# A change to a kernel

A Trainium2 kernel in Tile. Each change is traced through the code before it is run; then its result is given, and at the end why.

## The inputs

From the reference program:

~~~python
D_MODEL = 1024
BATCH = 1
SEQ = 512
DEPTH = 1
MIX_WIDTH = D_MODEL
ATTN_WIDTH = D_MODEL // 2
CONV_WIDTH = MIX_WIDTH - ATTN_WIDTH
HEAD_DIM = 64
N_HEADS = ATTN_WIDTH // HEAD_DIM
ROT_DIM = HEAD_DIM // 4
ROPE_THETA = 500000.0
MOBA_BLOCK = 256
MOBA_TOP_K = 3
Q_CHUNK = 64
CONV_WIDTH_K = 31
D_FF = 4 * D_MODEL
EPS = 1e-6
IN_COLS = 3 * ATTN_WIDTH + 2 * CONV_WIDTH
kernel_name = "hybrid_moba_conformer_parallel_heads"
_drawn_inputs = setup_inputs
def setup_inputs(seed: int = 0) -> dict:
    key = jax.random.key(seed)
    ks = jax.random.split(key, 16)
    f32 = jnp.float32
    L = DEPTH
    nrm = lambda k, shape, fan: jax.random.normal(k, shape, f32) * fan ** -0.5
    return {
        "x": jax.random.normal(ks[0], (BATCH, SEQ, D_MODEL), f32),
        "g_mix_norm": 1.0 + 0.02 * jax.random.normal(ks[1], (L, D_MODEL), f32),
        "w_in": nrm(ks[2], (L, D_MODEL, IN_COLS), D_MODEL),
        "b_glu": 0.02 * jax.random.normal(ks[3], (L, 2 * CONV_WIDTH), f32),
        "w_dw": nrm(ks[4], (L, CONV_WIDTH_K, 1, CONV_WIDTH), CONV_WIDTH_K),
        "b_dw": 0.02 * jax.random.normal(ks[5], (L, CONV_WIDTH), f32),
        "g_conv_ln": 1.0 + 0.02 * jax.random.normal(ks[6], (L, CONV_WIDTH), f32),
        "b_conv_ln": 0.02 * jax.random.normal(ks[7], (L, CONV_WIDTH), f32),
        "w_out": nrm(ks[8], (L, MIX_WIDTH, D_MODEL), MIX_WIDTH),
        "g_mlp_norm": 1.0 + 0.02 * jax.random.normal(ks[9], (L, D_MODEL), f32),
        "w_mlp_in": nrm(ks[10], (L, D_MODEL, D_FF), D_MODEL),
        "w_mlp_out": nrm(ks[11], (L, D_FF, D_MODEL), D_FF),
        "g_final": 1.0 + 0.02 * jax.random.normal(ks[12], (D_MODEL,), f32),
    }
def setup_inputs(seed=0):
    import zlib
    import numpy as np
    out = dict(_drawn_inputs(seed))
    spreads = {}
    factors = {'g_mix_norm': 5.251,
     'b_glu': 17.136,
     'b_dw': 13.095,
     'g_conv_ln': 58.118,
     'b_conv_ln': 22.66,
     'g_mlp_norm': 10.697,
     'g_final': 23.416}
    for name, (base, spread) in spreads.items():
        noise = np.random.default_rng([zlib.crc32(name.encode()), seed]).standard_normal(out[name].shape)
        drawn = base * np.exp(spread * noise) if base else spread * noise
        out[name] = __import__('jax').numpy.asarray(drawn.astype(out[name].dtype))
    for name, factor in factors.items():
        out[name] = (out[name] * factor).astype(out[name].dtype)
    return out
~~~

## The kernel

This version passes the check below.

~~~python
from collections import deque
from contextlib import ExitStack
import numpy as np
import concourse.bass as bass
import concourse.tile as tile
from concourse import mybir
from concourse._compat import with_exitstack
F32 = mybir.dt.float32
FR = mybir.dt.float32r
AF = mybir.ActivationFunctionType
OP = mybir.AluOpType
AX = mybir.AxisListType
P = 128
D = 1024
S = 512
NT = S // P
KD = D // P
AW = 512
CW = 512
NH = 8
HD = 64
HALF = 8
DFF = 4096
TAPS = 31
EPS = 1e-6
MASKED = -(2.0 ** 127)
POOL_BLOCKS = (0, 2)
CHUNK = 8
LAG = 3
PSTEP = 384
PCOLS = 1664
WARM = 24
C_BG = 0
C_BDW = 8
C_GLN = 12
C_BLN = 16
C_WDW = 20
C_COS = C_WDW + 4 * TAPS
C_SIN = C_COS + NT * HALF
C_G = C_SIN + NT * HALF
C_END = C_G + KD
@with_exitstack
def hybrid_layer(ctx: ExitStack, tc: tile.TileContext, x, pack, w_in, w_out, g_mlp, w1, w2, g_fin, out):
    nc = tc.nc
    perm = ctx.enter_context(tc.tile_pool(name="perm", bufs=1))
    psum = ctx.enter_context(tc.tile_pool(name="psum", bufs=8, space=bass.MemoryType.PSUM))
    ctx.enter_context(tc.manual_schedule())
    def acc(name):
        return psum.tile([P, 512], F32, tag="ps", name=name)
    def bank(name):
        return psum.tile([P, 512], F32, tag="ps", name=name)
    def f32(ap):
        return ap.bitcast(F32)
    def stat(name):
        return perm.tile([P, 1], F32, tag="st", name=name, bufs=32)
    def colblock(w, c):
        return w[:, c * P:(c + 1) * P].rearrange("(a p) b -> p a b", p=P)
    def rowpair(w, k, c0):
        return w[k * P:(k + 2) * P, c0:c0 + 512].rearrange("(a p) b -> p a b", p=P)
    srcs = []
    for i in range(4):
        srcs += [colblock(w_in, 16 + i), colblock(w_in, 12 + i)]
    for w in range(3):
        srcs += [rowpair(w_in, k, w * AW) for k in range(0, KD, 2)]
    for k0 in (0, 4):
        for hf in range(2):
            srcs += [rowpair(w_out, k, hf * 512) for k in (k0, k0 + 2)]
    for c in range(DFF // P // CHUNK):
        srcs += [colblock(w1, c * CHUNK + b) for b in range(CHUNK)]
        for hf in range(2):
            srcs += [rowpair(w2, c * CHUNK + k, hf * 512) for k in range(0, CHUNK, 2)]
    raws, parts = {}, {}
    RAW, SPL = 4, 3
    def load_unit():
        n = len(raws)
        if n < len(srcs):
            raw = perm.tile([P, 1024], F32, tag="raw", name=f"raw{n}", bufs=RAW)
            nc.sync.dma_start(raw.rearrange("p (a b) -> p a b", a=srcs[n].shape[1]), srcs[n])
            raws[n] = raw
    def split_unit(hi_eng=None):
        n = len(parts)
        if n < len(srcs):
            hi = perm.tile([P, 1024], FR, tag="wh", name=f"wh{n}", bufs=SPL)
            lo = perm.tile([P, 1024], FR, tag="wl", name=f"wl{n}", bufs=SPL)
            if hi_eng is nc.vector:
                nc.vector.tensor_copy(hi, raws[n])
            else:
                nc.scalar.copy(hi, raws[n])
            nc.vector.tensor_sub(lo, raws[n], f32(hi))
            a = srcs[n].shape[1]
            parts[n] = (hi.rearrange("p (a b) -> p a b", a=a), lo.rearrange("p (a b) -> p a b", a=a))
            load_unit()
    def resident_unit(hi, lo):
        n = len(parts)
        raw = raws[n].rearrange("p (a b) -> p a b", a=srcs[n].shape[1])
        nc.scalar.copy(hi, raw)
        nc.vector.tensor_sub(lo, raw, f32(hi))
        parts[n] = None
        nunit[0] += 1
        load_unit()
    nunit = [0]
    def unit(ahead=2):
        n = nunit[0]
        nunit[0] += 1
        while len(parts) < min(n + 1 + ahead, len(srcs)):
            split_unit()
        return parts[n]
    bgq = {"dve": deque(), "pool": deque()}
    credit = {"dve": 0.0, "pool": 0.0}
    share = {"dve": 0.6, "pool": 0.97}
    def background(us):
        for e, q in bgq.items():
            credit[e] += us * share[e]
            while q and credit[e] >= q[0][0]:
                cost, fn = q.popleft()
                credit[e] -= cost
                fn()
            if not q:
                credit[e] = min(credit[e], 0.0)
    def mm3(ps, sh, sl, mh, ml, first, last):
        nc.tensor.matmul(ps, sh, mh, start=first, stop=False)
        nc.tensor.matmul(ps, sh, ml, start=False, stop=False)
        nc.tensor.matmul(ps, sl, mh, start=False, stop=last)
        background(3 * mh.shape[-1] / 2400)
    xt = [perm.tile([P, D], F32, tag="x", name=f"x{t}", bufs=NT) for t in range(NT)]
    pk = perm.tile([P, C_END], F32, name="pk")
    for t in range(2):
        nc.sync.dma_start(xt[t], x[t * P:(t + 1) * P, :])
    nc.sync.dma_start(pk, pack)
    load_unit()
    load_unit()
    for t in range(2, NT):
        nc.sync.dma_start(xt[t], x[t * P:(t + 1) * P, :])
    load_unit()
    load_unit()
    mhalf = perm.tile([P, 1], F32, name="mhalf")
    nc.gpsimd.memset(mhalf, -0.5)
    ident = perm.tile([P, P], F32, name="ident")
    nc.gpsimd.memset(ident, 1.0)
    nc.gpsimd.affine_select(ident, ident, pattern=[[-1, P]], base=0, channel_multiplier=1,
                            compare_op=OP.is_equal, fill=0.0)
    warm = bank("warm")
    for _ in range(WARM):
        nc.tensor.transpose(warm[:, 0:P], ident, ident)
    identr = perm.tile([P, P], FR, name="identr")
    nc.vector.tensor_copy(identr, ident)
    maskf = perm.tile([P, P], F32, name="maskf")
    nc.gpsimd.memset(maskf, 0.0)
    nc.gpsimd.affine_select(maskf, maskf, pattern=[[-1, P]], base=0, channel_multiplier=1,
                            compare_op=OP.is_ge, fill=MASKED)
    maskr = perm.tile([P, P], FR, name="maskr")
    nc.vector.tensor_copy(maskr, maskf)
    def rsqrt_of(ssq, scale, add, name):
        ms = stat(f"ms_{name}")
        nc.gpsimd.tensor_scalar(ms, ssq, scale, add, op0=OP.mult, op1=OP.add)
        r = stat(f"r_{name}")
        nc.gpsimd.tensor_tensor(r, ms, mhalf, op=OP.pow)
        return r
    phA = ExitStack()
    pa = phA.enter_context(tc.tile_pool(name="pa", bufs=1))
    xh = perm.tile([P, KD, S], FR, tag="xh", name="xh")
    xl = perm.tile([P, KD, S], FR, tag="xl", name="xl")
    def norm1(t):
        xn = pa.tile([P, D], F32, tag="ptah", name=f"xn{t}", bufs=2)
        ssq = stat(f"ssq{t}")
        nc.scalar.activation(xn, xt[t], AF.Square, accum_out=ssq)
        r = rsqrt_of(ssq, 1.0 / D, EPS, f"n1{t}")
        nc.vector.tensor_scalar(xn, xt[t], r, None, op0=OP.mult)
        return xn
    KORD = (0, 2, 4, 6, 1, 3, 5, 7)
    def transpose_half(xns, hf):
        banks = [acc(f"tx{hf}{b}") for b in range(4)]
        for s in range(2):
            for c in KORD:
                nc.tensor.transpose(banks[c // 2][:, (c % 2) * 256 + s * P:(c % 2) * 256 + (s + 1) * P],
                                    xns[s][:, c * P:(c + 1) * P], ident)
        for c in KORD:
            tp = banks[c // 2][:, (c % 2) * 256:(c % 2 + 1) * 256]
            g = pk[:, C_G + c:C_G + c + 1]
            h, l = xh[:, c, hf * 256:(hf + 1) * 256], xl[:, c, hf * 256:(hf + 1) * 256]
            nc.scalar.activation(h, tp, AF.Copy, scale=g)
            nc.vector.scalar_tensor_tensor(l, tp, g, f32(h), op0=OP.mult, op1=OP.subtract)
    def block(ps, w, mh, ml, cols=slice(0, S)):
        for n, k in enumerate(KORD):
            mm3(ps[:, cols], w[0][:, k], w[1][:, k], mh[:, k, cols], ml[:, k, cols], n == 0, n == KD - 1)
    H0, H1 = slice(0, S // 2), slice(S // 2, S)
    xns = [norm1(0), norm1(1)]
    split_unit()
    transpose_half(xns, 0)
    split_unit()
    xns = [norm1(2), norm1(3)]
    hins, accs = {}, {}
    def wtap(i, j):
        c = C_WDW + i * TAPS + j
        return pk[:, c:c + 1]
    def conv_dve(i, j):
        if j == 0:
            nc.vector.tensor_scalar(accs[i], hins[i][:, 0:S], wtap(i, 0), pk[:, C_BDW + i:C_BDW + i + 1],
                                    op0=OP.mult, op1=OP.add)
        else:
            nc.vector.scalar_tensor_tensor(accs[i], hins[i][:, j:j + S], wtap(i, j), accs[i],
                                           op0=OP.mult, op1=OP.add)
    def conv_pool(i, j):
        if j == 0:
            nc.gpsimd.tensor_scalar(accs[i], hins[i][:, 0:S], wtap(i, 0), pk[:, C_BDW + i:C_BDW + i + 1],
                                    op0=OP.mult, op1=OP.add)
        else:
            tmp = pa.tile([P, S], F32, tag="ctmp", name=f"ct{i}_{j}", bufs=3)
            nc.scalar.activation(tmp, hins[i][:, j:j + S], AF.Copy, scale=wtap(i, j))
            nc.gpsimd.tensor_tensor(accs[i], accs[i], tmp, op=OP.add)
    def glu(i, zg, za):
        sg = pa.tile([P, S], F32, tag="sg", name=f"sg{i}", bufs=1)
        nc.scalar.activation(sg, zg, AF.Sigmoid, bias=pk[:, C_BG + 4 + i:C_BG + 5 + i])
        hin = pa.tile([P, TAPS - 1 + S], F32, tag="hin", name=f"hin{i}", bufs=4)
        nc.gpsimd.memset(hin[:, 0:TAPS - 1], 0.0)
        nc.vector.scalar_tensor_tensor(hin[:, TAPS - 1:], za, pk[:, C_BG + i:C_BG + i + 1], sg,
                                       op0=OP.add, op1=OP.mult)
        hins[i] = hin
        accs[i] = pa.tile([P, S], F32, tag="acc", name=f"acc{i}", bufs=4)
        e, fn, cost = ("pool", conv_pool, 1.33) if i in POOL_BLOCKS else ("dve", conv_dve, 0.67)
        for j in range(TAPS):
            bgq[e].append((cost, lambda i=i, j=j: fn(i, j)))
    z = [bank(f"u{n}") for n in range(3)]
    w = [unit(0), unit(1)]
    block(z[0], w[0], xh, xl, H0)
    block(z[1], w[1], xh, xl, H0)
    transpose_half(xns, 1)
    w.append(unit(0))
    block(z[2], w[2], xh, xl, H0)
    for n in range(3):
        block(z[n], w[n], xh, xl, H1)
        if n == 1:
            glu(0, z[0], z[1])
            split_unit()
    for n in range(3, 8):
        zn = bank(f"u{n}")
        block(zn, unit(), xh, xl)
        z.append(zn)
        if n % 2:
            glu(n // 2, z[n - 1], z[n])
    qTh = pa.tile([P, 4, S], FR, name="qTh")
    qTl = pa.tile([P, 4, S], FR, name="qTl")
    kTh = pa.tile([P, 4, S], FR, name="kTh")
    kTl = pa.tile([P, 4, S], FR, name="kTl")
    vh = pa.tile([P, NT, AW], FR, name="vh")
    vl = pa.tile([P, NT, AW], FR, name="vl")
    def kmajor(banks, mh, ml, k, w, kk, first, last):
        for t in range(NT):
            ts = slice(t * P, (t + 1) * P)
            mm3(banks[t], mh[:, k, ts], ml[:, k, ts], w[0][:, kk], w[1][:, kk], first, last)
    def rope(nm, t, ps):
        qf = pa.tile([P, AW], F32, tag="pr", name=f"{nm}f{t}", bufs=LAG + 1)
        nc.scalar.activation(qf, ps, AF.Copy, scale=HD ** -0.5 if nm == "q" else 1.0)
        qv = qf.rearrange("p (h d) -> p h d", h=NH)
        cos = pk[:, C_COS + t * HALF:C_COS + (t + 1) * HALF].unsqueeze(1).to_broadcast([P, NH, HALF])
        sin = pk[:, C_SIN + t * HALF:C_SIN + (t + 1) * HALF].unsqueeze(1).to_broadcast([P, NH, HALF])
        rt = pa.tile([P, 4, NH, HALF], F32, tag="rope", name=f"rp{nm}{t}", bufs=1)
        x1, x2 = qv[:, :, 0:HALF], qv[:, :, HALF:2 * HALF]
        nc.vector.tensor_tensor(rt[:, 0], x1, cos, op=OP.mult)
        nc.vector.tensor_tensor(rt[:, 1], x2, sin, op=OP.mult)
        nc.vector.tensor_tensor(rt[:, 2], x2, cos, op=OP.mult)
        nc.vector.tensor_tensor(rt[:, 3], x1, sin, op=OP.mult)
        nc.vector.tensor_tensor(x1, rt[:, 0], rt[:, 1], op=OP.subtract)
        nc.vector.tensor_tensor(x2, rt[:, 2], rt[:, 3], op=OP.add)
        return qf
    def rope_transpose(nm, t, qf):
        tp = bank(f"tp{nm}{t}")
        for p in range(4):
            nc.tensor.transpose(tp[:, p * P:(p + 1) * P], qf[:, p * P:(p + 1) * P], ident)
        h, l = (qTh, qTl) if nm == "q" else (kTh, kTl)
        tv = tp.rearrange("p (a b) -> p a b", a=4)
        hs, ls = h[:, :, t * P:(t + 1) * P], l[:, :, t * P:(t + 1) * P]
        nc.scalar.copy(hs, tv)
        nc.vector.tensor_sub(ls, tv, f32(hs))
    def project(nm, late):
        banks = [acc(f"{nm}{t}") for t in range(NT)]
        for kp in range(0, KD, 2):
            w = unit()
            for kk in range(2):
                kmajor(banks, xh, xl, kp + kk, w, kk, kp + kk == 0, kp + kk == KD - 1)
                if late:
                    late.popleft()()
        return banks
    def roped(nm, banks):
        qfs = [rope(nm, t, banks[t]) for t in range(NT)]
        return deque(lambda t=t: rope_transpose(nm, t, qfs[t]) for t in range(NT))
    share["dve"] = 0.7
    qb = project("q", deque())
    share["dve"] = 0.42
    kb = project("k", roped("q", qb))
    late = roped("k", kb)
    share["dve"] = 0.2
    vb = [acc(f"v{t}") for t in range(NT)]
    for kp in range(0, KD, 2):
        w = unit(1) if kp < 2 else None
        for kk in range(2):
            k = kp + kk
            if kp < 2:
                kmajor(vb, xh, xl, k, w, kk, k == 0, False)
                late.popleft()()
                late.popleft()()
    slots = [(h, qt) for h in range(NH) for qt in range(NT)]
    scored, probs, pT, tps = {}, {}, {}, {}
    def scores(h, qt):
        p, r0 = h // 2, (h % 2) * HD
        rows = slice(r0, r0 + HD)
        n = (qt + 1) * P
        qs = slice(qt * P, (qt + 1) * P)
        sp = bank(f"s{h}{qt}")
        qh, ql = qTh[rows, p, qs], qTl[rows, p, qs]
        kh, kl = kTh[rows, p, 0:n], kTl[rows, p, 0:n]
        nc.tensor.matmul(sp[:, 0:n], qh, kh, start=True, stop=False)
        nc.tensor.matmul(sp[:, 0:n], qh, kl, start=False, stop=False)
        nc.tensor.matmul(sp[:, 0:n], ql, kh, start=False, stop=False)
        nc.tensor.matmul(sp[:, qs], identr, maskr, start=False, stop=True)
        nm = stat(f"nm{h}{qt}")
        scored[h, qt] = sp, nm
    def row_max(h, qt):
        n = (qt + 1) * P
        sp, nm = scored[h, qt]
        nc.vector.tensor_reduce(nm, sp[:, 0:n], AX.X, OP.max, negate=True)
    def exponentials(h, qt):
        n = (qt + 1) * P
        sp, nm = scored.pop((h, qt))
        pr = pa.tile([P, S], F32, tag="pr", name=f"pr{h}{qt}", bufs=LAG + 1)
        sm = stat(f"sm{h}{qt}")
        nc.scalar.activation(pr[:, 0:n], sp[:, 0:n], AF.Exp, bias=nm, accum_out=sm)
        probs[h, qt] = pr, sm
    def normalise(h, qt):
        n = (qt + 1) * P
        pr, sm = probs[h, qt]
        rs = stat(f"rs{h}{qt}")
        nc.vector.reciprocal(rs, sm)
        nc.gpsimd.tensor_scalar(pr[:, 0:n], pr[:, 0:n], rs, 1.0, op0=OP.mult, op1=OP.mult)
    def prob_transpose(h, qt):
        pr, _ = probs.pop((h, qt))
        tp = bank(f"pt{h}{qt}")
        for j in range(qt + 1):
            nc.tensor.transpose(tp[:, j * P:(j + 1) * P], pr[:, j * P:(j + 1) * P], ident)
        tps[h, qt] = tp
    def key_tiles(pt, qt):
        back = 256 if qt == 3 else 0
        c0 = qt * P - back
        v = pt[:, c0:c0 + PSTEP * (qt + 1)].rearrange("p (a b) -> p a b", b=PSTEP)
        return v[:, :, back:back + P]
    def prob_high(h, qt):
        tp = tps[h, qt]
        if qt == 0:
            pT[h] = [pa.tile([P, PCOLS], FR, tag="ptah", name=f"ph{h}", bufs=2),
                     pa.tile([P, PCOLS], FR, tag="ptal", name=f"pl{h}", bufs=2)]
        nc.scalar.copy(key_tiles(pT[h][0], qt), tp[:, 0:(qt + 1) * P].rearrange("p (a b) -> p a b", b=P))
    def prob_low(h, qt):
        ph, pl = pT[h]
        tv = tps.pop((h, qt))[:, 0:(qt + 1) * P].rearrange("p (a b) -> p a b", b=P)
        nc.vector.tensor_sub(key_tiles(pl, qt), tv, f32(key_tiles(ph, qt)))
    mix, outs = {}, {}
    def values(h):
        p = h // 2
        ph, pl = pT.pop(h)
        op = bank(f"o{h}")
        outs[h] = op
        cs = slice(p * P, (p + 1) * P)
        for j in range(NT):
            q0 = j * P
            seen = slice(PSTEP * j + q0, PSTEP * j + S)
            mm3(op[:, q0:], vh[:, j, cs], vl[:, j, cs], ph[:, seen], pl[:, seen], j == 0, j == NT - 1)
    def mix_high(h):
        rows = slice((h % 2) * HD, (h % 2 + 1) * HD)
        nc.scalar.copy(mix["h"][rows, h // 2], outs[h][rows])
    def mix_low(h):
        p, rows = h // 2, slice((h % 2) * HD, (h % 2 + 1) * HD)
        op = outs.pop(h)
        nc.vector.tensor_sub(mix["l"][rows, p], op[rows], f32(mix["h"][rows, p]))
    ys = {}
    cps, cbs, lnr, yT = {}, {}, {}, {}
    def ln_transpose(t):
        cps[t] = acc(f"cp{t}")
        for i in range(4):
            nc.tensor.transpose(cps[t][:, i * P:(i + 1) * P], accs[i][:, t * P:(t + 1) * P], ident)
    def ln_stats(t):
        st = perm.tile([P, 6], F32, tag="bn", name=f"bn{t}", bufs=2)
        nc.vector.bn_stats(st, cps[t])
        mv = perm.tile([P, 2], F32, tag="mv", name=f"mv{t}", bufs=2)
        nc.vector.bn_aggr(mv, st)
        lnr[t] = mv, rsqrt_of(mv[:, 1:2], 1.0, EPS, f"ln{t}")
    def ln_scale(t):
        mv, r = lnr.pop(t)
        ys[t] = pa.tile([P, CW], F32, tag="hin", name=f"y{t}", bufs=4)
        nc.vector.tensor_scalar(ys[t], cps.pop(t), mv[:, 0:1], r, op0=OP.subtract, op1=OP.mult)
    def ln_back(i):
        cbs[i] = bank(f"cb{i}")
        for t in range(NT):
            nc.tensor.transpose(cbs[i][:, t * P:(t + 1) * P], ys[t][:, i * P:(i + 1) * P], ident)
    def ln_store(i):
        yT[i] = pa.tile([P, S], F32, tag="acc", name=f"yT{i}", bufs=4)
        nc.scalar.copy(yT[i], cbs.pop(i))
    def swish(i):
        nc.scalar.activation(yT[i], yT[i], AF.Silu, bias=pk[:, C_BLN + i:C_BLN + i + 1],
                             scale=pk[:, C_GLN + i:C_GLN + i + 1])
        nc.vector.tensor_copy(mix["h"][:, 4 + i], yT[i])
        nc.vector.tensor_sub(mix["l"][:, 4 + i], yT[i], f32(mix["h"][:, 4 + i]))
    events = []
    def at(place, fn, *args):
        events.append((place, len(events), fn, args))
    U = {}
    def take(n):
        U[n] = unit(0)
    def vmm(k, t):
        w, ts = U[17 + (k - 2) // 2], slice(t * P, (t + 1) * P)
        mm3(vb[t], xh[:, k, ts], xl[:, k, ts], w[0][:, k % 2], w[1][:, k % 2], False, k == KD - 1)
    def v_store(t):
        nc.scalar.copy(vh[:, t], vb[t])
        nc.vector.tensor_sub(vl[:, t], vb[t], f32(vh[:, t]))
    def mix_tiles():
        mix["h"] = perm.tile([P, KD, S], FR, tag="xh", name="mixh")
        mix["l"] = perm.tile([P, KD, S], FR, tag="xl", name="mixl")
    y0, y1 = {}, {}
    def omm(y, t, k, w, kk):
        if t not in y:
            y[t] = acc(f"y0{t}") if y is y0 else bank(f"y1{t}")
        ts = slice(t * P, (t + 1) * P)
        mm3(y[t], mix["h"][:, k, ts], mix["l"][:, k, ts], U[w][0][:, kk], U[w][1][:, kk], k == 0, False)
    def tap(e):
        if bgq[e]:
            bgq[e].popleft()[1]()
    NS = len(slots)
    for i, s in enumerate(slots):
        at(i, scores, *s)
        at(i + 0.2, row_max, *s)
        at(i + 0.6, exponentials, *s)
        at(i + 1.25, normalise, *s)
        at(i + LAG + 0.15, prob_transpose, *s)
        at(i + LAG + 0.4, prob_high, *s)
        at(i + LAG + 0.55, prob_low, *s)
    at(0, take, 17)
    at(0.7, split_unit)
    at(0.7, take, 18)
    at(3.2, split_unit)
    at(3.2, take, 19)
    for j in range(24):
        at(0.3 + j / 3, vmm, 2 + j // 4, j % 4)
    share["dve"] = share["pool"] = 0.0
    for i in range(10):
        at(i + 0.7, tap, "dve")
        at(i + 0.3, tap, "pool")
    at(7.9, mix_tiles)
    for t in range(NT):
        at(8.1 + 0.4 * t, v_store, t)
    for n, place in ((20, 5.7), (21, 18.7), (22, 22.7), (23, 30.6)):
        at(place, split_unit)
        at(place, take, n)
    for j in range(4):
        at(10.4 + 1.5 * j, ln_transpose, j)
        at(10.7 + 1.5 * j, ln_stats, j)
        at(11.5 + 1.5 * j, ln_scale, j)
        at(18.3 + j, ln_back, j)
        at(18.8 + j, ln_store, j)
    for h in range(NH):
        p = max(10.2, 4 * h + 8.3)
        at(p, values, h)
        at(p + 0.9, mix_high, h)
        at(p + 1.1, mix_low, h)
    for k in range(3):
        for j, d in enumerate((0.4, 1.7, 3.4)):
            at(8 * k + 14 + d, omm, y0, j, k, 20 + k // 2, k % 2)
    for k, place in enumerate((28.6, 29.4, 33.5)):
        at(place, omm, y0, 3, k, 20 + k // 2, k % 2)
    for t, place in enumerate((34.5, 35.5, 37, 38)):
        for k in range(3):
            at(place + 0.2 * k, omm, y1, t, k, 22 + k // 2, k % 2)
    for i in range(4):
        at(34.5 + i / 2, swish, i)
    for t in range(NT):
        at(39 + t / 4, omm, y0, t, 3, 21, 1)
        at(40 + t / 4, omm, y1, t, 3, 23, 1)
    events.sort(key=lambda e: e[:2])
    for _, _, fn, args in events:
        fn(*args)
    phA.close()
    pm = ctx.enter_context(tc.tile_pool(name="pm", bufs=1, reuse_waits="tile"))
    gml = perm.tile([P, D], F32, tag="gbc", name="gmlpbc", bufs=1)
    nc.scalar.dma_start(gml, bass.AP(tensor=g_mlp.tensor, offset=g_mlp.offset, ap=[[0, P], [1, D]]))
    c0 = {}
    def half_ssq(t, name):
        hn = pm.tile([P, D], F32, tag="ostage", name=f"{name}{t}", bufs=2)
        ssq = stat(f"ssq0{name}{t}")
        nc.scalar.activation(hn[:, 0:512], xt[t][:, 0:512], AF.Square, accum_out=ssq)
        c0[t] = stat(f"c0{name}{t}")
        nc.gpsimd.tensor_scalar(c0[t], ssq, 1.0 / D, EPS, op0=OP.mult, op1=OP.add)
    def norm(t, g, name, meanwhile=None, done=None):
        hn = pm.tile([P, D], F32, tag="ostage", name=f"{name}n{t}", bufs=2)
        ssq = stat(f"ssq1{name}{t}")
        nc.scalar.activation(hn[:, 512:], xt[t][:, 512:], AF.Square, accum_out=ssq)
        r = rsqrt_of(ssq, 1.0 / D, c0[t], f"{name}{t}")
        if meanwhile:
            meanwhile()
        for hf in range(2):
            cols = slice(hf * 512, (hf + 1) * 512)
            nc.vector.scalar_tensor_tensor(hn[:, cols], xt[t][:, cols], r, g[:, cols], op0=OP.mult, op1=OP.mult)
            if done:
                done(hn, t, cols)
        return hn
    ff = {}
    def ff_tiles(c):
        ff["h"] = pm.tile([P, CHUNK, S], FR, tag="ffh", name=f"ffh{c}")
        ff["l"] = pm.tile([P, CHUNK, S], FR, tag="ffl", name=f"ffl{c}")
    hTh = pm.tile([P, KD, S], FR, name="hTh")
    hTl = pm.tile([P, KD, S], FR, name="hTl")
    ff_tiles("w")
    for n in range(0, CHUNK, 2):
        resident_unit(ff["h"][:, n:n + 2], ff["l"][:, n:n + 2])
    def transpose_tile(t, src):
        tps = [acc(f"th{t}{b}") for b in range(2)]
        for c in range(KD):
            nc.tensor.transpose(tps[c // 4][:, (c % 4) * P:(c % 4 + 1) * P], src[:, c * P:(c + 1) * P], ident)
        return tps
    def store_tile(t, tps):
        for b, tp in enumerate(tps):
            h = hTh[:, 4 * b:4 * b + 4, t * P:(t + 1) * P]
            l = hTl[:, 4 * b:4 * b + 4, t * P:(t + 1) * P]
            tv = tp.rearrange("p (a b) -> p a b", a=4)
            nc.scalar.copy(h, tv)
            nc.vector.tensor_sub(l, tv, f32(h))
    hns = []
    for t in range(NT):
        for hf, ps in ((0, y0[t]), (1, y1[t])):
            cols = slice(hf * 512, (hf + 1) * 512)
            for k in range(4, KD):
                j = hf * 4 + k - 4
                ts = slice(t * P, (t + 1) * P)
                mm3(ps, mix["h"][:, k, ts], mix["l"][:, k, ts], ff["h"][:, j], ff["l"][:, j], False, k == KD - 1)
                if t and hf == 1 and k == 6:
                    th = transpose_tile(t - 1, hns[t - 1])
            if hf == 0 and t < 3:
                split_unit()
            nc.vector.tensor_add(xt[t][:, cols], xt[t][:, cols], ps)
            if hf == 0:
                half_ssq(t, "h")
        if t:
            hns.append(norm(t, gml, "h", lambda: store_tile(t - 1, th)))
        else:
            hns.append(norm(t, gml, "h"))
    NCH = DFF // P // CHUNK
    def relu_square(c, b, ps):
        rl = pm.tile([P, S], F32, tag="rl", name=f"rl{c}_{b}", bufs=2)
        nc.scalar.activation(rl, ps, AF.Relu)
        sq = pm.tile([P, S], F32, tag="sq", name=f"sq{c}_{b}", bufs=2)
        nc.vector.tensor_mul(sq, rl, rl)
        nc.scalar.copy(ff["h"][:, b], sq)
        nc.vector.tensor_sub(ff["l"][:, b], sq, f32(ff["h"][:, b]))
    def store(ot, t, cols):
        nc.sync.dma_start(out[t * P:(t + 1) * P, cols], ot[:, cols])
    gfi = None
    for c in range(NCH):
        ff_tiles(c)
        b0 = 0
        if c == 0:
            w = [unit(0) for n in range(3)]
            z = [bank(f"ff0_{n}") for n in range(3)]
            for n in range(3):
                block(z[n], w[n], hTh, hTl, H0)
                if n == 1:
                    store_tile(3, transpose_tile(3, hns[3]))
            for n in range(3):
                block(z[n], w[n], hTh, hTl, H1)
                relu_square(c, n, z[n])
                if n < 2:
                    split_unit()
            b0 = 3
            gfi = perm.tile([P, D], F32, tag="gbc", name="gfinbc", bufs=1)
            nc.scalar.dma_start(gfi, bass.AP(tensor=g_fin.tensor, offset=g_fin.offset, ap=[[0, P], [1, D]]))
        for b in range(b0, CHUNK):
            ps = bank(f"ff{c}_{b}")
            block(ps, unit(), hTh, hTl)
            relu_square(c, b, ps)
        def zmm(ps, k, t, w, first, last):
            ts = slice(t * P, (t + 1) * P)
            mm3(ps, ff["h"][:, k, ts], ff["l"][:, k, ts], w[0][:, k % 2], w[1][:, k % 2], first, last)
        for hf in range(2):
            cols = slice(hf * 512, (hf + 1) * 512)
            banks = [acc(f"z{c}{hf}{t}") for t in range(NT)]
            final = c == NCH - 1 and hf == 1
            tail = CHUNK - 4 if final else CHUNK
            for kp in range(0, tail, 2):
                w = unit()
                for k in (kp, kp + 1):
                    for t in range(NT):
                        zmm(banks[t], k, t, w, k == 0, k == CHUNK - 1)
            if not final:
                for t in range(NT):
                    nc.vector.tensor_add(xt[t][:, cols], xt[t][:, cols], banks[t])
                    if c == NCH - 1:
                        half_ssq(t, "f")
                continue
            w = [unit(0), unit(1)]
            for t in range(NT):
                for k in range(tail, CHUNK):
                    zmm(banks[t], k, t, w[(k - tail) // 2], False, k == CHUNK - 1)
                nc.vector.tensor_add(xt[t][:, cols], xt[t][:, cols], banks[t])
                norm(t, gfi, "f", done=store)
def _rope_tables():
    inv = np.float32(500000.0) ** (-np.arange(HALF, dtype=np.float32) * np.float32(2.0) / np.float32(2 * HALF))
    ang = np.arange(S, dtype=np.float32)[:, None] * inv.astype(np.float32)[None, :]
    return np.cos(ang).astype(np.float32), np.sin(ang).astype(np.float32)
def kernel(x, g_mix_norm, w_in, b_glu, w_dw, b_dw, g_conv_ln, b_conv_ln, w_out, g_mlp_norm, w_mlp_in,
           w_mlp_out, g_final):
    import concourse.bacc as bacc
    from concourse.bass_utils import run_bass_kernel_spmd
    def arr(a):
        return np.ascontiguousarray(np.asarray(a))
    pack = np.empty((P, C_END), np.float32)
    pack[:, C_BG:C_BG + 8] = arr(b_glu).reshape(8, P).T
    pack[:, C_BDW:C_BDW + 4] = arr(b_dw).reshape(4, P).T
    pack[:, C_GLN:C_GLN + 4] = arr(g_conv_ln).reshape(4, P).T
    pack[:, C_BLN:C_BLN + 4] = arr(b_conv_ln).reshape(4, P).T
    pack[:, C_WDW:C_COS] = arr(w_dw).reshape(TAPS, 4, P).transpose(2, 1, 0).reshape(P, 4 * TAPS)
    cos, sin = _rope_tables()
    pack[:, C_COS:C_SIN] = cos.reshape(NT, P, HALF).transpose(1, 0, 2).reshape(P, NT * HALF)
    pack[:, C_SIN:C_G] = sin.reshape(NT, P, HALF).transpose(1, 0, 2).reshape(P, NT * HALF)
    pack[:, C_G:C_END] = arr(g_mix_norm).reshape(KD, P).T
    arrays = {
        "x": arr(x).reshape(S, D),
        "pack": pack,
        "w_in": arr(w_in).reshape(D, -1),
        "w_out": arr(w_out).reshape(D, D),
        "g_mlp": arr(g_mlp_norm).reshape(1, D),
        "w1": arr(w_mlp_in).reshape(D, DFF),
        "w2": arr(w_mlp_out).reshape(DFF, D),
        "g_fin": arr(g_final).reshape(1, D),
    }
    nc = bacc.Bacc("TRN2", target_bir_lowering=False, num_devices=1)
    args = [nc.dram_tensor(n, a.shape, F32, kind="ExternalInput").ap() for n, a in arrays.items()]
    args.append(nc.dram_tensor("out", (S, D), F32, kind="ExternalOutput").ap())
    with tile.TileContext(nc) as tc:
        hybrid_layer(tc, *args)
    r = run_bass_kernel_spmd(nc, [arrays], core_ids=[0])
    return r.results[0]["out"].reshape(1, S, D)
~~~

## The check

Each version is built for the chip and then run in the instruction-level simulator with its race detector on. The run must end, and the outputs must be finite and agree with the reference within bounds. A version can fail by a data race, a semaphore race, a deadlock, NaN or inf, wrong values, a read of memory that it has not written, or a refusal by the build. The simulator fills memory that was never written with NaN and refuses most reads of bytes that still belong to an earlier tile. Tile gives a tile its slot at its first write; tiles of one tag take their slots in the order in which the code first writes them, while other ready work may be reordered; a deadlock over slots is found when the kernel is built. The race detector takes semaphore waits and drains, with what follows from them, as order. Queue order serves between TensorE's matmuls and transposes, except in the row-tile case below; on another engine it does not order a compute instruction's write after an earlier compute instruction's read, whatever the distance. It also counts as data races, when nothing orders them, two engines on one PSUM bank and 32-partition quadrant, reads included; two matmuls from different row tiles of one tiling mode into one bank and quadrant; and two Pool instructions in which different Q7 cores both read or both write the same 16 partitions, the cores being counted from each operand's start partition. A wait on an engine's compute instruction covers its earlier compute instructions. Most reads of SBUF or PSUM bytes last written under another tensor's name are refused, padding included.

## Change 1, to the kernel above

~~~diff
--- before.py
+++ after.py
@@ -29,7 +29,7 @@
 LAG = 3
 PSTEP = 384
 PCOLS = 1664
-WARM = 24
+WARM = 14
 C_BG = 0
 C_BDW = 8
 C_GLN = 12
@@ -71,22 +71,24 @@
             srcs += [rowpair(w2, c * CHUNK + k, hf * 512) for k in range(0, CHUNK, 2)]
     raws, parts = {}, {}
     RAW, SPL = 4, 3
-    def load_unit():
+    def load_unit(pieces=1):
         n = len(raws)
         if n < len(srcs):
             raw = perm.tile([P, 1024], F32, tag="raw", name=f"raw{n}", bufs=RAW)
-            nc.sync.dma_start(raw.rearrange("p (a b) -> p a b", a=srcs[n].shape[1]), srcs[n])
+            a = srcs[n].shape[1]
+            for i in range(pieces):
+                r = slice(i * a // pieces, (i + 1) * a // pieces)
+                nc.sync.dma_start(raw.rearrange("p (a b) -> p a b", a=a)[:, r], srcs[n][:, r])
             raws[n] = raw
-    def split_unit(hi_eng=None):
+    def split_unit(pieces=1):
         n = len(parts)
         if n < len(srcs):
             hi = perm.tile([P, 1024], FR, tag="wh", name=f"wh{n}", bufs=SPL)
             lo = perm.tile([P, 1024], FR, tag="wl", name=f"wl{n}", bufs=SPL)
-            if hi_eng is nc.vector:
-                nc.vector.tensor_copy(hi, raws[n])
-            else:
-                nc.scalar.copy(hi, raws[n])
-            nc.vector.tensor_sub(lo, raws[n], f32(hi))
+            for i in range(pieces):
+                c = slice(i * 1024 // pieces, (i + 1) * 1024 // pieces)
+                nc.scalar.copy(hi[:, c], raws[n][:, c])
+                nc.vector.tensor_sub(lo[:, c], raws[n][:, c], f32(hi[:, c]))
             a = srcs[n].shape[1]
             parts[n] = (hi.rearrange("p (a b) -> p a b", a=a), lo.rearrange("p (a b) -> p a b", a=a))
             load_unit()
@@ -124,14 +126,16 @@
         background(3 * mh.shape[-1] / 2400)
     xt = [perm.tile([P, D], F32, tag="x", name=f"x{t}", bufs=NT) for t in range(NT)]
     pk = perm.tile([P, C_END], F32, name="pk")
-    for t in range(2):
+    def load_x(t):
         nc.sync.dma_start(xt[t], x[t * P:(t + 1) * P, :])
+    load_x(0)
     nc.sync.dma_start(pk, pack)
+    load_x(1)
+    load_unit(2)
     load_unit()
     load_unit()
-    for t in range(2, NT):
-        nc.sync.dma_start(xt[t], x[t * P:(t + 1) * P, :])
-    load_unit()
+    load_x(2)
+    load_x(3)
     load_unit()
     mhalf = perm.tile([P, 1], F32, name="mhalf")
     nc.gpsimd.memset(mhalf, -0.5)
@@ -160,35 +164,48 @@
     pa = phA.enter_context(tc.tile_pool(name="pa", bufs=1))
     xh = perm.tile([P, KD, S], FR, tag="xh", name="xh")
     xl = perm.tile([P, KD, S], FR, tag="xl", name="xl")
-    def norm1(t):
-        xn = pa.tile([P, D], F32, tag="ptah", name=f"xn{t}", bufs=2)
-        ssq = stat(f"ssq{t}")
-        nc.scalar.activation(xn, xt[t], AF.Square, accum_out=ssq)
-        r = rsqrt_of(ssq, 1.0 / D, EPS, f"n1{t}")
-        nc.vector.tensor_scalar(xn, xt[t], r, None, op0=OP.mult)
-        return xn
-    KORD = (0, 2, 4, 6, 1, 3, 5, 7)
-    def transpose_half(xns, hf):
+    def transpose_half(hf):
         banks = [acc(f"tx{hf}{b}") for b in range(4)]
         for s in range(2):
-            for c in KORD:
-                nc.tensor.transpose(banks[c // 2][:, (c % 2) * 256 + s * P:(c % 2) * 256 + (s + 1) * P],
-                                    xns[s][:, c * P:(c + 1) * P], ident)
-        for c in KORD:
-            tp = banks[c // 2][:, (c % 2) * 256:(c % 2 + 1) * 256]
+            for c in range(KD):
+                nc.tensor.transpose(banks[c % 4][:, c // 4 * 256 + s * P:c // 4 * 256 + (s + 1) * P],
+                                    xt[2 * hf + s][:, c * P:(c + 1) * P], ident)
+        return banks
+    def store_half(hf, banks):
+        for c in range(KD):
+            tp = banks[c % 4][:, c // 4 * 256:(c // 4 + 1) * 256]
             g = pk[:, C_G + c:C_G + c + 1]
             h, l = xh[:, c, hf * 256:(hf + 1) * 256], xl[:, c, hf * 256:(hf + 1) * 256]
             nc.scalar.activation(h, tp, AF.Copy, scale=g)
             nc.vector.scalar_tensor_tensor(l, tp, g, f32(h), op0=OP.mult, op1=OP.subtract)
+    rs, rq = [], []
+    def norm1(t):
+        junk = pa.tile([P, D], F32, tag="ptah", name=f"junk{t}", bufs=2)
+        ssq = stat(f"ssq{t}")
+        nc.scalar.activation(junk, xt[t], AF.Square, accum_out=ssq)
+        r = perm.tile([P, 1], F32, tag="r1", name=f"r1{t}", bufs=NT)
+        ms = stat(f"ms_n1{t}")
+        nc.gpsimd.tensor_scalar(ms, ssq, 1.0 / D, EPS, op0=OP.mult, op1=OP.add)
+        nc.gpsimd.tensor_tensor(r, ms, mhalf, op=OP.pow)
+        q = perm.tile([P, 1], F32, tag="rq", name=f"rq{t}", bufs=NT)
+        nc.gpsimd.tensor_scalar(q, r, HD ** -0.5, 1.0, op0=OP.mult, op1=OP.mult)
+        rs.append(r)
+        rq.append(q)
+    def scales_on_rows():
+        rb = acc("rb")
+        for t in range(NT):
+            nc.tensor.matmul(rb[:, t * P:(t + 1) * P], rs[t].to_broadcast([P, P]), ident, start=True, stop=True)
+        rbc = pa.tile([P, S], F32, tag="osum", name="rbc", bufs=1)
+        nc.scalar.copy(rbc, rb)
+        return rbc
     def block(ps, w, mh, ml, cols=slice(0, S)):
-        for n, k in enumerate(KORD):
-            mm3(ps[:, cols], w[0][:, k], w[1][:, k], mh[:, k, cols], ml[:, k, cols], n == 0, n == KD - 1)
+        for k in range(KD):
+            mm3(ps[:, cols], w[0][:, k], w[1][:, k], mh[:, k, cols], ml[:, k, cols], k == 0, k == KD - 1)
     H0, H1 = slice(0, S // 2), slice(S // 2, S)
-    xns = [norm1(0), norm1(1)]
+    tx = transpose_half(0)
+    split_unit(2)
+    store_half(0, tx)
     split_unit()
-    transpose_half(xns, 0)
-    split_unit()
-    xns = [norm1(2), norm1(3)]
     hins, accs = {}, {}
     def wtap(i, j):
         c = C_WDW + i * TAPS + j
@@ -210,10 +227,12 @@
             nc.gpsimd.tensor_tensor(accs[i], accs[i], tmp, op=OP.add)
     def glu(i, zg, za):
         sg = pa.tile([P, S], F32, tag="sg", name=f"sg{i}", bufs=1)
-        nc.scalar.activation(sg, zg, AF.Sigmoid, bias=pk[:, C_BG + 4 + i:C_BG + 5 + i])
+        nc.vector.tensor_mul(sg, zg, rbc)
+        nc.scalar.activation(sg, sg, AF.Sigmoid, bias=pk[:, C_BG + 4 + i:C_BG + 5 + i])
         hin = pa.tile([P, TAPS - 1 + S], F32, tag="hin", name=f"hin{i}", bufs=4)
         nc.gpsimd.memset(hin[:, 0:TAPS - 1], 0.0)
-        nc.vector.scalar_tensor_tensor(hin[:, TAPS - 1:], za, pk[:, C_BG + i:C_BG + i + 1], sg,
+        nc.vector.tensor_mul(hin[:, TAPS - 1:], za, rbc)
+        nc.vector.scalar_tensor_tensor(hin[:, TAPS - 1:], hin[:, TAPS - 1:], pk[:, C_BG + i:C_BG + i + 1], sg,
                                        op0=OP.add, op1=OP.mult)
         hins[i] = hin
         accs[i] = pa.tile([P, S], F32, tag="acc", name=f"acc{i}", bufs=4)
@@ -224,12 +243,17 @@
     w = [unit(0), unit(1)]
     block(z[0], w[0], xh, xl, H0)
     block(z[1], w[1], xh, xl, H0)
-    transpose_half(xns, 1)
+    tx = transpose_half(1)
+    split_unit()
+    store_half(1, tx)
     w.append(unit(0))
     block(z[2], w[2], xh, xl, H0)
+    for t in range(NT):
+        norm1(t)
     for n in range(3):
         block(z[n], w[n], xh, xl, H1)
         if n == 1:
+            rbc = scales_on_rows()
             glu(0, z[0], z[1])
             split_unit()
     for n in range(3, 8):
@@ -242,15 +266,14 @@
     qTl = pa.tile([P, 4, S], FR, name="qTl")
     kTh = pa.tile([P, 4, S], FR, name="kTh")
     kTl = pa.tile([P, 4, S], FR, name="kTl")
-    vh = pa.tile([P, NT, AW], FR, name="vh")
-    vl = pa.tile([P, NT, AW], FR, name="vl")
+    vhl = pa.tile([P, NT, NH, 2, HD], FR, name="vhl")
     def kmajor(banks, mh, ml, k, w, kk, first, last):
         for t in range(NT):
             ts = slice(t * P, (t + 1) * P)
             mm3(banks[t], mh[:, k, ts], ml[:, k, ts], w[0][:, kk], w[1][:, kk], first, last)
     def rope(nm, t, ps):
         qf = pa.tile([P, AW], F32, tag="pr", name=f"{nm}f{t}", bufs=LAG + 1)
-        nc.scalar.activation(qf, ps, AF.Copy, scale=HD ** -0.5 if nm == "q" else 1.0)
+        nc.scalar.activation(qf, ps, AF.Copy, scale=rq[t] if nm == "q" else rs[t])
         qv = qf.rearrange("p (h d) -> p h d", h=NH)
         cos = pk[:, C_COS + t * HALF:C_COS + (t + 1) * HALF].unsqueeze(1).to_broadcast([P, NH, HALF])
         sin = pk[:, C_SIN + t * HALF:C_SIN + (t + 1) * HALF].unsqueeze(1).to_broadcast([P, NH, HALF])
@@ -355,22 +378,26 @@
         nc.vector.tensor_sub(key_tiles(pl, qt), tv, f32(key_tiles(ph, qt)))
     mix, outs = {}, {}
     def values(h):
-        p = h // 2
         ph, pl = pT.pop(h)
         op = bank(f"o{h}")
         outs[h] = op
-        cs = slice(p * P, (p + 1) * P)
         for j in range(NT):
-            q0 = j * P
-            seen = slice(PSTEP * j + q0, PSTEP * j + S)
-            mm3(op[:, q0:], vh[:, j, cs], vl[:, j, cs], ph[:, seen], pl[:, seen], j == 0, j == NT - 1)
-    def mix_high(h):
+            seen = slice(PSTEP * j + j * P, PSTEP * j + S)
+            v = vhl[:, j, h].rearrange("p a d -> p (a d)")
+            nc.tensor.matmul(op[:, j * P:], v, ph[:, seen], start=j == 0, stop=False)
+            nc.tensor.matmul(op[:, j * P:], v, pl[:, seen], start=False, stop=j == NT - 1)
+    def mix_sum(h):
         rows = slice((h % 2) * HD, (h % 2 + 1) * HD)
-        nc.scalar.copy(mix["h"][rows, h // 2], outs[h][rows])
-    def mix_low(h):
-        p, rows = h // 2, slice((h % 2) * HD, (h % 2 + 1) * HD)
         op = outs.pop(h)
-        nc.vector.tensor_sub(mix["l"][rows, p], op[rows], f32(mix["h"][rows, p]))
+        low = pa.tile([HD, S], F32, tag="sg", name=f"ol{h}", bufs=1)
+        nc.scalar.copy(low, op[HD:])
+        if h % 2 == 0:
+            outs["sum"] = pa.tile([P, S], F32, tag="osum", name=f"os{h}", bufs=1)
+        nc.vector.tensor_add(outs["sum"][rows], op[0:HD], low)
+    def mix_split(h):
+        hi, lo = mix["h"][:, h // 2], mix["l"][:, h // 2]
+        nc.scalar.copy(hi, outs["sum"])
+        nc.vector.tensor_sub(lo, outs["sum"], f32(hi))
     ys = {}
     cps, cbs, lnr, yT = {}, {}, {}, {}
     def ln_transpose(t):
@@ -409,8 +436,9 @@
         w, ts = U[17 + (k - 2) // 2], slice(t * P, (t + 1) * P)
         mm3(vb[t], xh[:, k, ts], xl[:, k, ts], w[0][:, k % 2], w[1][:, k % 2], False, k == KD - 1)
     def v_store(t):
-        nc.scalar.copy(vh[:, t], vb[t])
-        nc.vector.tensor_sub(vl[:, t], vb[t], f32(vh[:, t]))
+        v = vb[t].rearrange("p (h d) -> p h d", h=NH)
+        nc.scalar.activation(vhl[:, t, :, 0], v, AF.Copy, scale=rs[t])
+        nc.vector.scalar_tensor_tensor(vhl[:, t, :, 1], v, rs[t], f32(vhl[:, t, :, 0]), op0=OP.mult, op1=OP.subtract)
     def mix_tiles():
         mix["h"] = perm.tile([P, KD, S], FR, tag="xh", name="mixh")
         mix["l"] = perm.tile([P, KD, S], FR, tag="xl", name="mixl")
@@ -458,8 +486,9 @@
     for h in range(NH):
         p = max(10.2, 4 * h + 8.3)
         at(p, values, h)
-        at(p + 0.9, mix_high, h)
-        at(p + 1.1, mix_low, h)
+        at(p + 0.9, mix_sum, h)
+        if h % 2:
+            at(p + 1.3, mix_split, h)
     for k in range(3):
         for j, d in enumerate((0.4, 1.7, 3.4)):
             at(8 * k + 14 + d, omm, y0, j, k, 20 + k // 2, k % 2)
@@ -482,24 +511,18 @@
     nc.scalar.dma_start(gml, bass.AP(tensor=g_mlp.tensor, offset=g_mlp.offset, ap=[[0, P], [1, D]]))
     c0 = {}
     def half_ssq(t, name):
-        hn = pm.tile([P, D], F32, tag="ostage", name=f"{name}{t}", bufs=2)
+        sq = pm.tile([P, S], F32, tag="rl", name=f"{name}{t}", bufs=2)
         ssq = stat(f"ssq0{name}{t}")
-        nc.scalar.activation(hn[:, 0:512], xt[t][:, 0:512], AF.Square, accum_out=ssq)
+        nc.scalar.activation(sq, xt[t][:, 0:512], AF.Square, accum_out=ssq)
         c0[t] = stat(f"c0{name}{t}")
         nc.gpsimd.tensor_scalar(c0[t], ssq, 1.0 / D, EPS, op0=OP.mult, op1=OP.add)
-    def norm(t, g, name, meanwhile=None, done=None):
+    def norm_stats(t, name):
         hn = pm.tile([P, D], F32, tag="ostage", name=f"{name}n{t}", bufs=2)
         ssq = stat(f"ssq1{name}{t}")
         nc.scalar.activation(hn[:, 512:], xt[t][:, 512:], AF.Square, accum_out=ssq)
-        r = rsqrt_of(ssq, 1.0 / D, c0[t], f"{name}{t}")
-        if meanwhile:
-            meanwhile()
-        for hf in range(2):
-            cols = slice(hf * 512, (hf + 1) * 512)
-            nc.vector.scalar_tensor_tensor(hn[:, cols], xt[t][:, cols], r, g[:, cols], op0=OP.mult, op1=OP.mult)
-            if done:
-                done(hn, t, cols)
-        return hn
+        return hn, rsqrt_of(ssq, 1.0 / D, c0[t], f"{name}{t}")
+    def norm_scale(hn, t, r, g, cols):
+        nc.vector.scalar_tensor_tensor(hn[:, cols], xt[t][:, cols], r, g[:, cols], op0=OP.mult, op1=OP.mult)
     ff = {}
     def ff_tiles(c):
         ff["h"] = pm.tile([P, CHUNK, S], FR, tag="ffh", name=f"ffh{c}")
@@ -536,10 +559,12 @@
             nc.vector.tensor_add(xt[t][:, cols], xt[t][:, cols], ps)
             if hf == 0:
                 half_ssq(t, "h")
+        hn, r = norm_stats(t, "h")
         if t:
-            hns.append(norm(t, gml, "h", lambda: store_tile(t - 1, th)))
-        else:
-            hns.append(norm(t, gml, "h"))
+            store_tile(t - 1, th)
+        for hf in range(2):
+            norm_scale(hn, t, r, gml, slice(hf * 512, (hf + 1) * 512))
+        hns.append(hn)
     NCH = DFF // P // CHUNK
     def relu_square(c, b, ps):
         rl = pm.tile([P, S], F32, tag="rl", name=f"rl{c}_{b}", bufs=2)
@@ -548,8 +573,16 @@
         nc.vector.tensor_mul(sq, rl, rl)
         nc.scalar.copy(ff["h"][:, b], sq)
         nc.vector.tensor_sub(ff["l"][:, b], sq, f32(ff["h"][:, b]))
-    def store(ot, t, cols):
-        nc.sync.dma_start(out[t * P:(t + 1) * P, cols], ot[:, cols])
+    def final_norm(t, before):
+        ot, r = norm_stats(t, "f")
+        if before:
+            before()
+        def finish():
+            for hf in range(2):
+                cols = slice(hf * 512, (hf + 1) * 512)
+                norm_scale(ot, t, r, gfi, cols)
+                nc.sync.dma_start(out[t * P:(t + 1) * P, cols], ot[:, cols])
+        return finish
     gfi = None
     for c in range(NCH):
         ff_tiles(c)
@@ -593,11 +626,13 @@
                         half_ssq(t, "f")
                 continue
             w = [unit(0), unit(1)]
+            finish = None
             for t in range(NT):
                 for k in range(tail, CHUNK):
                     zmm(banks[t], k, t, w[(k - tail) // 2], False, k == CHUNK - 1)
                 nc.vector.tensor_add(xt[t][:, cols], xt[t][:, cols], banks[t])
-                norm(t, gfi, "f", done=store)
+                finish = final_norm(t, finish)
+            finish()
 def _rope_tables():
     inv = np.float32(500000.0) ** (-np.arange(HALF, dtype=np.float32) * np.float32(2.0) / np.float32(2 * HALF))
     ang = np.arange(S, dtype=np.float32)[:, None] * inv.astype(np.float32)[None, :]
~~~

### Trace

1. The diff, in order.
   - `WARM` goes from 24 to 14.
   - `load_unit(pieces)` and `split_unit(pieces)` cut one unit's DMA, or its copy and subtract. Tags: `raw` (4 slots), `wh`/`wl` (`SPL` = 3).
   - Load order becomes x0, pack, x1, three units, x2, x3, one unit.
   - `norm1` now only gives `rs[t]`, `rq[t]`. `transpose_half` works on raw `xt`, and `store_half` is separate. `scales_on_rows` is new (PSUM tag `ps`, SBUF tag `osum`). `block` runs k in order.
   - The opening has two splits, then an added `split_unit()` between `transpose_half(1)` and `store_half(1, tx)`.
   - `glu` multiplies by `rbc`, and `rope` scales by `rq`/`rs`.
   - `vh`/`vl` become `vhl`; `values`, `mix_sum`, `mix_split`, `v_store` are rewritten (tags `sg`, `osum`).
   - `half_ssq` moves to tag `rl`. `norm` splits into stats and scale. `final_norm` defers its finish by one tile.

2. Pieces. `srcs[0]` is a `colblock`, so a = 8 and the two DMA slices are 0:4 and 4:8. The splits cover columns 0:512 and 512:1024. Together they cover 1024 columns, so `hi` and `lo` are fully written. Initial loads number 1 + 2 + 1 = 4, equal to `RAW`. No remaining caller passes `hi_eng`.

3. Transposes. Bank `c % 4`, column `c // 4 * 256 + s * P`: c = 0 goes to bank 0 at 0 and 128, c = 5 to bank 1 at 256 and 384, c = 7 to bank 3 at 256 and 384. `store_half` reads the same `c % 4` and `c // 4 * 256`, so mapping and reader agree.

4. How many split units are alive in the opening? `split_unit(2)` makes part 0 and `split_unit()` part 1. Then `w = [unit(0), unit(1)]`. For `unit(0)`, n = 0 and the bound is 0 + 1 + 0 = 1, so nothing is split. For `unit(1)`, n = 1 and the bound is 1 + 1 + 1 = 3 while `len(parts)` is 2, so part 2 is split. All three `wh` and all three `wl` slots now hold parts 0, 1, 2.

5. The next code is `block(z[0], w[0], xh, xl, H0)`, `block(z[1], w[1], xh, xl, H0)`, `tx = transpose_half(1)`, then the added `split_unit()`. Here n = 3: `wh3` and `wl3` are the fourth tiles of three-slot tags, so each needs a slot that part 0, 1 or 2 gives up, and of these part 0 has its last reader first in the code. Is part 0 finished? No: `block(z[n], w[n], xh, xl, H1)` with n = 0 still reads `w[0]`, later in the code.

6. What does that last reader need? It streams `xh[:, k, 256:512]` and `xl[:, k, 256:512]`, whose only writers are in `store_half(1, tx)`, written after the added split. The ScalarE order as written is `nc.scalar.copy(hi[:, c], raws[n][:, c])` for part 3, then `nc.scalar.activation(h, tp, AF.Copy, scale=g)`. VectorE has the same pair: the `lo` subtraction, then the `l` write. The Trainium skill's PSUM page describes the ScalarE and VectorE queues as strict FIFO, so a blocked head keeps back what follows it.

7. The cycle: the part 3 copy waits for TensorE's H1 block on `w[0]`; that block waits for `store_half(1)`; that store sits behind the part 3 copy on ScalarE. Could emission be reordered so that the store goes first? The body enters `tc.manual_schedule()`, so the written order is taken to stand. The definition of that mode is not printed; were it to reorder ready work, the store could overtake the split and the cycle would open.

8. Check against the earlier version: it too had three parts after `unit(1)`, but its fourth split came under `if n == 1`, after the H1 blocks of `w[0]` and `w[1]`. That is legal with three slots. The new split comes ahead of both, and `w.append(unit(0))` needs only 0 + 2 + 1 = 3 parts, already present. Nothing printed releases part 0 sooner.

9. PSUM slots. First writes run warm, tx00..03, u0, u1, tx10 (eight), then tx11 on warm's slot, tx12 and tx13 on tx00 and tx01, u2 on tx02, `rb` on tx03. Those earlier readers are all in `store_half(0)`, before. No second cycle.

10. `scales_on_rows`: stationary r[k] broadcast over m with `ident` gives out[m, n] = r[n], as `rbc` needs. The four `start=True` matmuls use disjoint columns and none accumulates, so clearing the bank's bits costs nothing. `norm1` for all four tiles precedes it.

11. Algebra. The scale r is per token: `rbc` on columns for the gated units before their biases, `rs[t]` on rows for k and v, `rq[t]` = r/8 for q. The causal scores therefore see normalised operands.

12. `values`: `vhl[:, j, h]` is [128, 2, 64], flattened to 128 contiguous columns, so output rows 0:64 hold the high part and 64:128 the low. `mix_sum` copies `op[HD:]` to partitions 0:64, then adds with one PSUM input and one SBUF input. `osum`: `os0` is written at 11.1 and 13.2 and split at 13.6; `os2` is written first at 17.2. `omm` with k = 0 starts at 14.4, k = 1 at 22.4 against a split at 21.6. Both orders close.

13. Tail. `ostage` has two slots: at t = 1 tile 1 is taken, then tile 0 finishes; at t = 2 tile 0's slot is free. `half_ssq` on `rl` writes a scratch tile that has no later reader. `gbc` is untouched.

14. Weighing: data mapping and arithmetic hold. The one fault is the added `split_unit()` with `SPL` = 3 and part 2 already taken by `unit(1)`. In written order it is certain, needs no unlucky timing, and is met before any output. The forecast is a deadlock over the `wh`/`wl` slots, found at build. The remaining doubt is the unprinted meaning of `manual_schedule`.

Verdict before the run: it deadlocks (chance of passing: 10 in 100).

### Result

The version deadlocked.

~~~text
DeadlockException: Deadlock detected!
Tile wh3_243 (needed by I-245, InstTensorCopy from kernel.py::90) is waiting for a slot of tag 'wh' of pool 'perm' (bufs=3); all of that tag's slots are held by wh0_136, wh1_160, wh2_169.
Tile raw7_247 (needed by I-248, InstDMACopy from kernel.py::81) is waiting for a slot of tag 'raw' of pool 'perm' (bufs=4); all of that tag's slots are held by raw3_80, raw4_142, raw5_164, raw6_173.
If the tiles on a line above must be live at the same time, raise bufs= for their tag or give some of them another tag.
  line 669, in kernel: with tile.TileContext(nc) as tc:
~~~

## Trying a fix

Steps 5 to 7 found this fault. `wh3_243` is part 3's `hi`, and holders `wh0_136`, `wh1_160`, `wh2_169` are parts 0 to 2. On the second line, `raw7_247` waits behind `raw3_80`, which that same blocked split must read. The early split must go; the one under `if n == 1` supplies part 3.

~~~diff
--- before.py
+++ after.py
@@ -245,5 +245,4 @@
     block(z[1], w[1], xh, xl, H0)
     tx = transpose_half(1)
-    split_unit()
     store_half(1, tx)
     w.append(unit(0))
~~~

Part 3 is now split after both H1 blocks of `w[0]` and `w[1]`, so part 0's slots can be released and `raw3` can be read and freed for `raw7`. `w.append(unit(0))` still finds three parts. No tile is added; `osum` costs 2 KiB, and a recount puts both pools near 206 KiB of about 208. Remaining risks are the partition shifts in `mix_sum` and the broadcast matmul in `scales_on_rows`, neither run yet. Chance of passing: 86 in 100.

The patched version passed the check.

The pass confirms that the early split caused the deadlock and that the lines after it satisfy this check; the patched version was not run on a chip. It cures the fault, adding no wait, and gives up preparing part 3 ahead of `store_half(1, tx)`. "The early split must go" is too strong: it could move after the H1 block at n = 0, which no run tested. The space total and the partition shifts were not tested alone.

## Why change 1 failed

The deciding rule, that a tag's slot has to be released before a further tile is first written there, comes from the check's description and the build's message; the order comes from the code. Before the change, the fourth split came only after both stored halves of `xh` and `xl` and the H1 blocks of `w[0]` and `w[1]`, so the release it needed never depended on work behind it.

On a chip. The build stops while the instructions are being ordered, so no program exists and nothing reaches a chip.

The trace in hindsight. Steps 4 to 7 decided it, and they hold. Recounted: four initial loads, eight first writes in `ps` before `tx11` takes the warm slot, and events at 11.1, 13.2, 13.6, 17.2, 14.4, 22.4 and 21.6 all agree with the code. Step 7 left open what `manual_schedule` does, since its definition is not printed; the result settles that no reordering opened the cycle. The mapping, algebra and tail checks of steps 10 to 13 had no run of their own in the failing version; the patched version, with the same lines, bears out their outcome in the simulator.

To carry over. When the first write of a tile is moved or added, count the tiles of its tag first written before it against the tag's `bufs`; here every `split_unit()` and `unit(ahead)` call counts. If all slots are taken, find the last uses of the tiles that hold them, and check that for at least one of these tiles nothing that its last use waits for depends on the new write or stands behind it in an order that is kept, as under `manual_schedule()` here.
